# A change to a kernel

A Trainium2 kernel in raw Bass. Each change is traced through the code before it is run; then its result is given, and at the end why.

## The inputs

From the reference program:

~~~python
D_MODEL = 1024
BATCH = 1
SEQ = 512
DEPTH = 1
CHUNK = 128
SGU_HEADS = 8
SGU_HEAD_DIM = D_MODEL // SGU_HEADS
SGU_WIDTH = SGU_HEADS * SGU_HEAD_DIM
POOL_WINDOWS = (2, 4, 8, 16)
POOL_GROUPS = len(POOL_WINDOWS)
POOL_WIDTH = D_MODEL
POOL_GROUP_DIM = POOL_WIDTH // POOL_GROUPS
N_BRANCHES = 2
SPLIT_SGU = 2 * SGU_WIDTH
SPLIT_POOL = SPLIT_SGU + POOL_WIDTH
IN_WIDTH = SPLIT_POOL + N_BRANCHES * D_MODEL
N_EXPERTS = 16
N_EXPERT_GROUPS = 4
EXPERTS_PER_GROUP = N_EXPERTS // N_EXPERT_GROUPS
TOP_K = 2
D_EXPERT = D_MODEL // 2
N_MOD = 6
EPS = 1e-6
kernel_name = 'hybrid_sgu_pool_grouped_moe_adaln'
_drawn_inputs = setup_inputs
def setup_inputs(seed: int = 0) -> dict:
    key = jax.random.key(seed)
    ks = jax.random.split(key, 24)
    f32 = jnp.float32
    nrm = lambda k, shape, s: jax.random.normal(k, shape, f32) * s
    L, D = DEPTH, D_MODEL
    return {
        'x': nrm(ks[0], (BATCH, SEQ, D), 1.0),
        'c': nrm(ks[1], (BATCH, D), 1.0),
        'w_ada': nrm(ks[2], (L, D, N_MOD * D), 0.5 * D ** -0.5),
        'b_ada': nrm(ks[3], (L, N_MOD * D), 0.02),
        'norm_mix_g': 1.0 + nrm(ks[4], (L, D), 0.02),
        'w_in': nrm(ks[5], (L, D, IN_WIDTH), D ** -0.5),
        'v_norm_g': 1.0 + nrm(ks[6], (L, SGU_WIDTH), 0.02),
        'sgu_w': nrm(ks[7], (L, SGU_HEADS, CHUNK, CHUNK), CHUNK ** -0.5),
        'sgu_b': 1.0 + nrm(ks[8], (L, SGU_HEADS, CHUNK), 0.1),
        'pool_w': nrm(ks[9], (L, POOL_GROUPS, POOL_GROUP_DIM, POOL_GROUP_DIM), POOL_GROUP_DIM ** -0.5),
        'pool_scale': 1.0 + nrm(ks[10], (L, POOL_WIDTH), 0.1),
        'w_branch_a': nrm(ks[11], (L, SGU_WIDTH, D), SGU_WIDTH ** -0.5),
        'w_branch_b': nrm(ks[12], (L, POOL_WIDTH, D), POOL_WIDTH ** -0.5),
        'w_out': nrm(ks[13], (L, D, D), D ** -0.5),
        'norm_ffn_g': 1.0 + nrm(ks[14], (L, D), 0.02),
        'router_w': nrm(ks[15], (D, N_EXPERTS), D ** -0.5),
        'router_bias': nrm(ks[16], (N_EXPERTS,), 0.01),
        'w_exp_gate': nrm(ks[17], (L, N_EXPERTS, D, D_EXPERT), D ** -0.5),
        'w_exp_up': nrm(ks[18], (L, N_EXPERTS, D, D_EXPERT), D ** -0.5),
        'w_exp_down': nrm(ks[19], (L, N_EXPERTS, D_EXPERT, D), D_EXPERT ** -0.5),
        'final_norm_g': 1.0 + nrm(ks[20], (D,), 0.02),
    }
def setup_inputs(seed=0):
    import zlib
    import numpy as np
    out = dict(_drawn_inputs(seed))
    spreads = {}
    factors = {'norm_mix_g': 6.159,
     'v_norm_g': 17.753,
     'final_norm_g': 8.116,
     'norm_ffn_g': 8.0,
     'router_bias': 4.248}
    for name, (base, spread) in spreads.items():
        noise = np.random.default_rng([zlib.crc32(name.encode()), seed]).standard_normal(out[name].shape)
        drawn = base * np.exp(spread * noise) if base else spread * noise
        out[name] = jnp.asarray(drawn.astype(out[name].dtype))
    for name, factor in factors.items():
        out[name] = (out[name] * factor).astype(out[name].dtype)
    return out
~~~

## The kernel

This version passes the check below. Parts that the changes do not touch are left out, as marked.

~~~python
from contextlib import ExitStack
import concourse.bass as bass
from concourse import mybir
F32 = mybir.dt.float32
F32R = mybir.dt.float32r
I32 = mybir.dt.int32
ALU = mybir.AluOpType
ACT = mybir.ActivationFunctionType
AX_X = mybir.AxisListType.X
ds = bass.ds
P = 128
SEQ = 512
NT = SEQ // P
D = 1024
ND = D // P
NH = 8
E = 16
# ... lines 18 to 21 left out
EPS = 1e-6
CH = 2048
CC = CH // ND
RING_A = 4
RING = 6
V0, U0, P0, G0, O0 = 0, 4, 8, 12, 28
M0 = 32
# ... lines 29 to 32 left out
TILES_MAX = E + 8
SKIP = 5000
def tokens_moe_kernel(nc, A, out):
# ... lines 36 to 43 left out
    x_rows = A["x"][0].rearrange("(t p) d -> p t d", p=P)
# ... lines 45 to 50 left out
    with ctx:
        def sb(name, shape, dt=F32):
            return ctx.enter_context(nc.sbuf_tensor(name, shape, dt))
        def sem(name):
            return ctx.enter_context(nc.semaphore(name))
        ps = ctx.enter_context(nc.psum_tensor("ps", [P, 8, 512], F32))
        raw = sb("raw", [P, RING, CH])
        wsplit = sb("wsplit", [P, RING, 2, CH], F32R)
        mx = sb("mx", [P, NT * D])
        tmp = sb("tmp", [P, 2 * D])
        ident = sb("ident", [P, P])
        ones = sb("ones", [P, P])
        before = sb("before", [P, P])
        iota1 = sb("iota1", [P, P])
        router = sb("router", [P, ND, E])
        cols = sb("cols", [P, 48])
        c_silu = sb("c_silu", [P, ND])
# ... lines 68 to 74 stand in the diff
        pos1 = sb("pos1", [P, NT, E])
        info = sb("info", [P, NT, E, 3])
        base = sb("base", [P, TILES_MAX])
        expert_of = sb("expert_of", [P, 32], I32)
        row_w = sb("row_w", [P, TILES_MAX])
        row_dest = sb("row_dest", [P, TILES_MAX], I32)
        tok_idx = sb("tok_idx", [P, 1], I32)
        dest_now = sb("dest_now", [P, 1], I32)
        iota_i = sb("iota_i", [P, P], I32)
        tok_i = sb("tok_i", [P, NT], I32)
        tok_f = sb("tok_f", [P, NT])
        with nc.sbuf_tensor("hT", [P, 2, ND, SEQ], F32R) as hT:
# ... lines 87 to 95 left out
        hf = raw[:, 4:6, :].rearrange("p s (t d) -> p (s t) d", d=D)
        shf, gff = raw[:, 0, 0:D], raw[:, 0, D:2 * D]
        ya = wsplit[:, 2:4, :, :].rearrange("p s a (b n) -> p s (a b) n", n=SEQ)
        yb = wsplit[:, 4:6, :, :].rearrange("p s a (b n) -> p s (a b) n", n=SEQ)
        wnat = tmp[:, D:2 * D]
# ... lines 101 to 108 left out
        gf = tmp[:, D:2 * D]
        hfT = work[:, 0:2 * D].rearrange("p (b k m) -> p b k m", b=2, m=P)
# ... lines 111 to 114 left out
        x_in = [sem(f"x_in{t}") for t in range(NT)]
        wnat_in, bsb_in, router_in, bb_in = map(sem, ("wnat_in", "bsb_in", "router_in", "bb_in"))
        bias_in, wpool_in, gff_in, x_again = map(sem, ("bias_in", "wpool_in", "gff_in", "x_again"))
        landed = [sem(f"landed{s}") for s in range(RING)]
        hi_ready, lo_ready, chunk_used, ada_used, ada_step = map(
            sem, ("hi_ready", "lo_ready", "chunk_used", "ada_used", "ada_step"))
        consts, pool_step, causal, cols_t, cols_ready, c_ready = map(
            sem, ("consts", "pool_step", "causal", "cols_t", "cols_ready", "c_ready"))
        maccb_zero, mod_used, mod_row_ready = map(sem, ("maccb_zero", "mod_used", "mod_row_ready"))
        ws_t, ws_ready, squares, xhat_ready, xT_t, mod_mm, mod_ready, gain_ready = map(
            sem, ("ws_t", "ws_ready", "squares", "xhat_ready", "xT_t", "mod_mm", "mod_ready", "gain_ready"))
        h_aff, h_hi, h_lo = map(sem, ("h_aff", "h_hi", "h_lo"))
        chain = sem("chain")
        v_gelu, v_centred, v_square, v_ready, u_ready = map(
            sem, ("v_gelu", "v_centred", "v_square", "v_ready", "u_ready"))
        s_mm, ya_f, ya_hi, ya_lo = map(sem, ("s_mm", "ya_f", "ya_hi", "ya_lo"))
        zp_read, pooled_ready, mix_mm, yb_hi, yb_lo = map(
            sem, ("zp_read", "pooled_ready", "mix_mm", "yb_hi", "yb_lo"))
# ... lines 133 to 140 stand in the diff
        silu_ready, a_ready, a_trans, aT_hi, aT_lo, y_ready, dest_ready, scattered = map(
# ... lines 142 to 147 stand in the diff
        merged = u
        z, win_a, win_b = (mx[:, i * (16 + SEQ):(i + 1) * (16 + SEQ)] for i in range(3))
        pooled = mx[:, 2048:4096].rearrange("p (b k n) -> p b k n", b=2, k=2)
        sig_a = tmp[:, 0:D].rearrange("p (b n) -> p b n", b=2)
        sig_b = tmp[:, D:2 * D].rearrange("p (b n) -> p b n", b=2)
        at = [0]
        def small(n):
# ... lines 155 to 161 stand in the diff
        r_ge, r_gt = (small(NT * E * EG).rearrange("p (g a b) -> p g a b", a=EG, b=EG) for _ in range(2))
        r_cnt, r_x, r_x2, r_x3, r_cum = (small(E) for _ in range(5))
        r_le = small(8 * E).rearrange("p (k e) -> p k e", k=8)
        r_8, r_8b = small(8), small(8)
        sub_ready = sem("sub_ready")
        def mix_hi(act, activation, i):
            for j in range(2):
                m = 2 * (3 - i) + j
                act.wait_ge(mix_mm, 2 * i + j + 1)
                activation(yb[:, 0, m, :], ps[:, 2 * i + j, :], ACT.Copy,
                           scale=cols[:, 24 + m:25 + m]).then_inc(yb_hi, 1)
        def mix_lo(dve, V, i):
            for j in range(2):
                m = 2 * (3 - i) + j
                dve.wait_ge(yb_hi, 2 * i + j + 1)
                V.scalar_tensor_tensor(out=yb[:, 1, m, :], in0=ps[:, 2 * i + j, :], scalar=cols[:, 24 + m:25 + m],
                                       in1=yb[:, 0, m, :].bitcast(F32), op0=ALU.mult,
                                       op1=ALU.subtract).then_inc(yb_lo, 1)
        def turned(act, activation, t):
            act.wait_ge(hf_t, t + 1)
            if t >= 2:
# ... lines 183 to 196 stand in the diff
            return r % RING_A, 16 * (r // RING_A + 1)
        def wait_reg(engine, semaphore, value, least=1):
            if not isinstance(value, int):
                value = engine.to_reg(value)
# ... lines 201 to 203 left out
        def _(sp):
            def load(slot, src, k):
                sp.dma_start(raw[:, slot, :].rearrange("p (k n) -> p k n", k=k), src).then_inc(landed[slot], 16)
            for i, name in enumerate(("c", "norm_mix_g", "v_norm_g", "pool_scale")):
                sp.dma_start(rows_c[8 * i:8 * i + 8, :],
                            A[name].rearrange("a (k p) -> (a k) p", p=P)).then_inc(rows_in, 16)
            sp.dma_start(rows_c[32:48, :],
                         A["b_ada"][:, 0:2 * D].rearrange("a (k p) -> (a k) p", p=P)).then_inc(rows_in, 16)
            def first_used(r):
                sp.wait_ge(mod_used if r % 2 else ada_used, r // 2 + 1)
            for r in range(RAW_ADA):
# ... lines 215 to 220 stand in the diff
                else:
                    sp.wait_ge(lo_ready, n - RING_A + 1)
                if n < U0:
                    half, kh = n // 2, n % 2
                    load(n % RING_A, w_in[:, 4 * kh:4 * kh + 4, D + half * 512:D + half * 512 + 512], 4)
                elif n < P0:
                    load(n % RING_A, w_in[:, :, (n - U0) * CC:(n - U0 + 1) * CC], ND)
# ... lines 228 to 230 left out
            sp.wait_ge(s_mm, NH)
            sp.dma_start(raw[:, 4, :].rearrange("p (a n) -> p a n", n=256),
                         A["pool_w"][0].rearrange("g (k p) n -> p (g k) n", p=P)).then_inc(wpool_in, 16)
            with sp.Fori(0, 4) as q:
                for j, (w, c0) in enumerate(((w_in, 3 * D), (w_a, 0), (w_in, 4 * D), (w_b, 0))):
                    wait_reg(sp, lo_ready, q * 4 + (P0 + 1 + j))
                    wait_reg(sp, ada_used, q * 4 + (1 + j))
                    load(j, w[:, :, ds(q * CC + c0, CC)], ND)
                for j in range(4):
                    wait_reg(sp, lo_ready, q * 4 + (G0 + 1 + j))
# ... lines 241 to 247 stand in the diff
            sp.wait_ge(lo_ready, O0 + 1)
            sp.dma_start(gff, A["norm_ffn_g"][0].partition_broadcast(P)).then_inc(gff_in, 16)
            for c in range(2):
                sp.wait_ge(lo_ready, M0 - 1 + c)
                load(c + 2, w_gate[0, :, 4 * c:4 * c + 4, :], 4)
            for t in range(NT):
                sp.wait_ge(hf_ready, t + 1)
                sp.dma_start(hf_out[:, t, :], hf[:, t, :]).then_inc(hf_saved, 16)
            sp.wait_ge(hf_saved, 16 * NT)
            sp.wait_ge(hf_t, NT)
            for c in range(2):
                load(c + 4, w_up[0, :, 4 * c:4 * c + 4, :], 4)
            def weights(i, e, e_prev):
                for c in range(RING):
                    wait_reg(sp, lo_ready, i * 6 + (30 + c - 5))
# ... lines 263 to 272 left out
            tiles = sp.value_load(expert_of[0:1, 31:32], min_val=0, max_val=7) + E
# ... lines 274 to 290 left out
        def _(pool):
# ... lines 292 to 310 left out
            g.tensor_copy(tok_f[:, :], tok_i[:, :]).then_inc(consts, 1)
            pool.wait_ge(wnat_in, 16)
            w_ihj = wnat.rearrange("p (h j) -> p h j", h=NH)
            g.affine_select(out=w_ihj, in_=w_ihj, compare_op=ALU.is_ge, fill=0.0, base=0,
                            pattern=[[0, NH], [-1, P]], channel_multiplier=1).then_inc(causal, 1)
            pool.wait_ge(mix_mm, NH)
            g.memset(macc_b, 0.0).then_inc(maccb_zero, 1)
            pool.wait_ge(maccb_zero, 1)
            pool.dma_start(macc_b[0:1, :], A["b_ada"][:, 2 * D:6 * D]).then_inc(bb_in, 16)
            def gather(j):
                wait_reg(pool, idx_ready, j + 1)
# ... lines 322 to 324 left out
                                     bounds_check=SEQ - 1, oob_is_err=False).then_inc(gathered, 16)
            def scatter(j):
                wait_reg(pool, y_ready, j + 1)
                wait_reg(pool, dest_ready, j + 1)
# ... lines 329 to 334 stand in the diff
                gather(j)
            scatter(0)
            gather(3)
# ... lines 338 to 340 left out
            pool.wait_ge(tiles_ready, 1)
            tiles = pool.value_load(expert_of[0:1, 31:32], min_val=0, max_val=7) + E
            with pool.Fori(14, tiles - 1) as i:
                scatter(i - 1)
                gather(i + 2)
            scatter(tiles - 2)
# ... lines 347 to 359 stand in the diff
                    act.wait_ge(chunk_used, used)
                A_(wsplit[:, n, 0, :], raw[:, slot, :], ACT.Copy).then_inc(hi_ready, 1)
            act.wait_ge(cols_ready, 1)
            A_(c_silu[:, :], cols[:, 0:ND], ACT.Silu).then_inc(c_ready, 1)
            for t in range(NT):
                act.wait_ge(x_in[t], 16)
                if t:
                    act.wait_ge(squares, t)
                A_(raw[:, 5, 0:D], x_tiles[:, t, :], ACT.Square, accum_out=stats[:, t:t + 1]).then_inc(squares, 1)
            act.wait_ge(ws_t, 1)
            A_(wsT, ps[:, 5:7, :].rearrange("p b n -> p (b n)"), ACT.Copy).then_inc(ws_ready, 1)
            for i in range(RAW_ADA // 2):
# ... lines 372 to 374 left out
                A_(mod_row, ps[0:1, 7, CC:2 * CC], ACT.Copy).then_inc(mod_row_ready, 1)
# ... lines 376 to 418 left out
            with act.Fori(0, 4) as q:
                def hi_next(j):
                    act.wait_ge(landed[(j + 1) % 4], (q * 2 + (RAW_G // 4 + 1 + (2 if j == 3 else 0))) * 16)
                    act.wait_ge(chunk_used, q * 4 + (G0 + j))
                    A_(wsplit[:, (j + 1) % 2, 0, :], raw[:, (j + 1) % 4, :], ACT.Copy).then_inc(hi_ready, 1)
                hi_next(0)
                act.wait_ge(chunk_used, q * 4 + (G0 + 1))
                for b in range(2):
                    A_(sig_a[:, b, :], ps[:, b, :], ACT.Sigmoid).then_inc(gate_ready, 1)
                hi_next(1)
                hi_next(2)
                act.wait_ge(chunk_used, q * 4 + (G0 + 3))
                for b in range(2):
                    A_(sig_b[:, b, :], ps[:, 4 + b, :], ACT.Sigmoid).then_inc(gate_ready, 1)
                hi_next(3)
            act.wait_ge(chunk_used, G0 + 15)
            act.wait_ge(merge_b, ND)
# ... lines 436 to 446 stand in the diff
            turned(act, A_, NT - 1)
# ... lines 448 to 454 stand in the diff
                   ACT.Copy).then_inc(hg_hi, 1)
            def silu(i, gate_used):
# ... lines 457 to 468 stand in the diff
            def tile(i, gate_used):
                def hi_c(c):
                    act.wait_ge(landed[c], (i + (2, 2, 3, 3, 2, 2)[c] + (13 if c < 4 else 0)) * 16)
                    act.wait_ge(chunk_used, i * 6 + (31 + c))
                    A_(wsplit[:, c, 0, :], raw[:, c, :], ACT.Copy).then_inc(hi_ready, 1)
                hi_c(0)
                hi_c(1)
                silu(i, gate_used)
                hi_c(2)
                hi_c(3)
                rows_hi(i + 1)
                hi_c(4)
                hi_c(5)
                a_hi(i)
# ... lines 483 to 505 stand in the diff
        @block.vector
        def _(dve):
            V = nc.vector
            steps = [0]
            def step(ins):
                steps[0] += 1
                ins.then_inc(chain, 1)
            def done():
                dve.wait_ge(chain, steps[0])
            def lo(n, slot):
                V.tensor_tensor(wsplit[:, n, 1, :], raw[:, slot, :], wsplit[:, n, 0, :].bitcast(F32),
                                ALU.subtract).then_inc(lo_ready, 1)
            def lo_n(n, slot):
                dve.wait_ge(hi_ready, n + 1)
                lo(split_slot(n), slot)
            def inv_rms(col, n):
                m, yv, sq = stats[:, col:col + n], nrm[:, 0:n], nrm[:, NT:NT + n]
                yi, mi = nrm[:, 0:n].bitcast(I32), m.bitcast(I32)
                step(V.tensor_scalar(m, m, 1.0 / D, EPS, ALU.mult, ALU.add))
                done()
                step(V.tensor_scalar(yi, mi, 1, None, ALU.logical_shift_right))
                done()
                step(V.tensor_scalar(yi, yi, -1.0, float(0x5F3759DF), ALU.mult, ALU.add))
                done()
                for last in (False, False, True):
                    step(V.tensor_tensor(sq, yv, yv, ALU.mult))
                    done()
                    step(V.scalar_tensor_tensor(out=sq, in0=sq, scalar=-0.5, in1=m, op0=ALU.mult, op1=ALU.mult))
# ... lines 534 to 539 stand in the diff
                    ins = V.scalar_tensor_tensor(out=acc, in0=raw[:, slot, k * CC:(k + 1) * CC],
                                                 scalar=c_silu[:, k:k + 1], in1=acc, op0=ALU.mult, op1=ALU.add)
                    if k < ND - 1:
                        ins.then_inc(ada_step, 1)
                        dve.wait_ge(ada_step, a * (ND - 1) + (k + 1))
# ... lines 545 to 549 left out
            for i in range(RAW_ADA // 2):
# ... lines 551 to 555 left out
                V.tensor_reduce(macc_a[:, i * CC:(i + 1) * CC], ada_prod.rearrange("p k n -> p n k"), AX_X,
                                ALU.add).then_inc(ada_used, 1)
# ... lines 558 to 690 left out
            for b in range(4):
                dve.wait_ge(row_mm, b + 1)
                dst = gm if b < 2 else shf
                V.tensor_copy(dst[:, (b % 2) * 512:(b % 2) * 512 + 512], ps[:, 4 + b, :]).then_inc(row_ready, 1)
            lo_n(O0 + 1, 1)
            dve.wait_ge(gff_in, 16)
            for b in range(4):
# ... lines 698 to 702 left out
                else:
                    ins = V.tensor_copy(gf[:, c], ps[:, 4 + b, :])
                ins.then_inc(row_ready, 1)
            lo_n(O0 + 2, 2)
            dve.wait_ge(x_again, 16)
            dve.wait_ge(row_ready, 8)
            def residual(t, half):
                b = 4 * half + t
                step(V.tensor_tensor(ps[:, b, :], ps[:, b, :], gm[:, half * 512:half * 512 + 512], ALU.mult))
# ... lines 712 to 741 stand in the diff
            done()
            V.tensor_tensor(r_d3, lg, r_4.unsqueeze(2).broadcast_to(te), ALU.subtract).then_inc(sub_ready, 1)
            dve.wait_ge(expd, 1)
            step(V.tensor_reduce(r_4, r_p3, AX_X, ALU.add))
# ... lines 746 to 748 left out
            step(V.tensor_tensor(r_p3, r_p3, r_4.unsqueeze(2).broadcast_to(te), ALU.mult))
# ... lines 750 to 782 left out
            V.tensor_tensor(r_m.rearrange("p (g e) -> p g e", e=EG), top_g,
                            r_gr.unsqueeze(2).broadcast_to(ge3), ALU.mult).then_inc(mask_ready, 1)
            dve.wait_ge(mask_ready, 1)
            step(V.tensor_tensor(r_p, r_p, r_m, ALU.mult))
            step(V.tensor_tensor(r_d3, r_m3, iota1[:, 0:E].unsqueeze(1).broadcast_to(te), ALU.mult))
            done()
            step(V.tensor_reduce(r_4, r_p3, AX_X, ALU.add))
            step(V.tensor_reduce(r_4b, r_d3, AX_X, ALU.max))
# ... lines 791 to 798 stand in the diff
            dve.wait_ge(pos_mm, 1)
            step(V.scalar_tensor_tensor(out=pos1[:, :, :], in0=ps[:, 2, 0:NT * E].rearrange("p (t e) -> p t e", t=NT),
                                        scalar=1.0, in1=r_m3, op0=ALU.add, op1=ALU.mult))
            step(V.tensor_copy(r_cnt, ps[:, 2, NT * E:NT * E + E]))
            done()
            def select(j, e):
                dve.wait_ge(idx_mm, j)
                for t in range(NT):
                    ins = V.tensor_scalar(sel[:, t, :], iota1[:, :], base[:, ds(j, 1)], pos1[:, t, ds(e, 1)],
# ... lines 808 to 853 left out
            V.tensor_copy(expert_of[:, 31:32], r_cum[:, E - 1:E]).then_inc(tiles_ready, 1)
            dve.wait_ge(tiles_ready, 1)
            def hidden(i, up_used):
                dve.wait_ge(silu_ready, i + 1)
                dve.wait_ge(chunk_used, up_used)
                dve.wait_ge(a_trans, i)
                V.tensor_tensor(a_t, ps[:, 1, :], act_g, ALU.mult).then_inc(a_ready, 1)
# ... lines 861 to 863 left out
                                aT[:, 0, :, :].rearrange("p k m -> p (k m)").bitcast(F32),
                                ALU.subtract).then_inc(aT_lo, 1)
            def destination(j):
# ... lines 867 to 873 stand in the diff
                lo_c(0)
                lo_c(1)
                select(i + 2, e2)
                lo_c(2)
                hidden(i, up_used)
                lo_c(3)
                rows_lo(i + 1)
                lo_c(4)
                lo_c(5)
                if prev:
# ... lines 884 to 914 stand in the diff
                nc.tensor.matmul(out, w_hi, m_hi_, start=first, stop=False)
                nc.tensor.matmul(out, w_hi, m_lo_, start=False, stop=False)
                return nc.tensor.matmul(out, w_lo, m_hi_, start=False, stop=last)
            pe.wait_ge(consts, 1)
            pe.wait_ge(rows_in, 80)
            nc.tensor.transpose(ps[:, 7, 32:80], rows_c, ident[0:48, 0:48]).then_inc(cols_t, 1)
            def mod_row_products(i):
# ... lines 922 to 928 left out
                for k in range(ND):
                    mm = nc.tensor.matmul(ps[0:1, 7, CC:2 * CC], c_silu[:, k:k + 1],
                                          raw[:, r % RING_A, k * CC:(k + 1) * CC], start=(k == 0), stop=(k == ND - 1))
                mm.then_inc(mod_used, 1)
            def mod_columns(i):
# ... lines 934 to 939 left out
                for m in range(2):
                    mm = nc.tensor.matmul(ps[:, 7, 4 * i + 2 + m:4 * i + 3 + m], mod_row[:, m * P:(m + 1) * P],
                                          ones[0:1, 0:1], start=True, stop=True)
                mm.then_inc(mod_mm, 1)
            def x_turn(k):
                for t in range(NT):
                    mm = nc.tensor.transpose(ps[:, k, t * P:(t + 1) * P], x_tiles[:, t, k * P:(k + 1) * P],
# ... lines 947 to 950 left out
            for h in range(NH):
                mm = nc.tensor.transpose(ps[:, 5 + h // 4, (h % 4) * P:(h % 4 + 1) * P], wnat[:, h * P:(h + 1) * P],
# ... lines 953 to 969 left out
            def wblock(s, part, k, width):
                return wsplit[:, s, part, k * width:(k + 1) * width]
            def by_token(n, stationary, bank):
                s, kh = split_slot(n), n % 2
                for t in range(NT):
                    for k in range(4):
                        kk = 4 * kh + k
                        if n == V0 and t == 0:
                            pe.wait_ge(h_lo, k + 1)
# ... lines 979 to 986 stand in the diff
                    for k in range(ND):
                        col = k * CC + m * P
                        w_hi, w_lo = wsplit[:, s, 0, col:col + P], wsplit[:, s, 1, col:col + P]
                        mm = three(ps[:, bank + m, :], w_hi, w_lo, moving[:, 0, k, :], moving[:, 1, k, :],
                                   k == 0, k == ND - 1)
                mm.then_inc(chunk_used, 1)
            for n in range(V0, U0):
                pe.wait_ge(lo_ready, n + 1)
                if n:
                    pe.wait_ge(h_lo, ND)
                by_token(n, hT, 4 * (n // 2))
            for n in range(U0, P0):
                pe.wait_ge(lo_ready, n + 1)
# ... lines 1000 to 1006 left out
            for h in range(NH):
                pe.wait_ge(u_ready, h + 1)
                for c in range(NT):
                    mm = nc.tensor.matmul(ps[:, h, c * P:(c + 1) * P], v[:, c * D + h * P:c * D + (h + 1) * P],
                                          wsT[:, h * P:(h + 1) * P], start=True, stop=True)
                mm.then_inc(s_mm, 1)
            def mix(i):
# ... lines 1014 to 1016 left out
                for dj in range(2):
                    for k in range(2):
                        col = (2 * g + k) * 256 + dj * P
                        mm = nc.tensor.matmul(ps[:, 2 * i + dj, :], raw[:, 4, col:col + P], pooled[:, i % 2, k, :],
                                              start=(k == 0), stop=(k == 1))
                    mm.then_inc(mix_mm, 1)
            for n in range(P0, G0):
                pe.wait_ge(lo_ready, n + 1)
# ... lines 1025 to 1030 left out
            pe.wait_ge(ya_lo, NH)
            with pe.Fori(0, 4) as q:
                for j in range(4):
                    pe.wait_ge(lo_ready, q * 4 + (G0 + j + 1))
                    pe.wait_ge(yb_lo, 2 * j + 2)
                    by_feature(j % 2, (hT, ya, hT, yb)[j], 2 * j)
# ... lines 1037 to 1059 stand in the diff
                if t:
                    pe.wait_ge(hfT_ready, t)
                for k in range(ND):
                    mm = nc.tensor.transpose(ps[:, k // 4, (k % 4) * P:(k % 4 + 1) * P], hf[:, t, k * P:(k + 1) * P],
                                             ident[:, :])
# ... lines 1065 to 1080 stand in the diff
                pe.wait_ge(idx_ready, j)
                for t in range(NT):
                    mm = nc.tensor.matmul(ps[:, 7, 0:3], sel[:, t, :],
                                          info[:, t, ds(e, 1), :].rearrange("p a n -> p (a n)"),
                                          start=(t == 0), stop=(t == NT - 1))
                mm.then_inc(idx_mm, 1)
            def turn(j):
                pe.wait_ge(gathered, j * 16 + 16)
                pe.wait_ge(hg_lo, j)
                for k in range(ND):
                    mm = nc.tensor.transpose(ps[:, 2 + k // 4, (k % 4) * P:(k % 4 + 1) * P],
                                             hg[:, k * P:(k + 1) * P], ident[:, :])
                mm.then_inc(hg_t, 1)
            def gate_up(i, first_chunk, slot0):
                pe.wait_ge(hg_lo, i + 1)
                for c in range(4):
                    pe.wait_ge(lo_ready, first_chunk + (c + 1))
                    for k in range(4):
                        kk = 4 * (c % 2) + k
                        mm = three(ps[:, c // 2, :], hgT[:, 0, kk, :], hgT[:, 1, kk, :],
                                   wblock(slot0 + c, 0, k, 512), wblock(slot0 + c, 1, k, 512), kk == 0, kk == ND - 1)
                    mm.then_inc(chunk_used, 1)
            def down(i, first_chunk):
                pe.wait_ge(aT_lo, i + 1)
                pe.wait_ge(y_ready, i)
                for c in range(2):
                    pe.wait_ge(lo_ready, first_chunk + (c + 1))
                    for k in range(2):
                        for half in range(2):
                            w = 2 * k + half
                            mm = three(ps[:, 5 + half, :], aT[:, 0, 2 * c + k, :], aT[:, 1, 2 * c + k, :],
# ... lines 1112 to 1114 left out
            def turn_hidden(i):
                pe.wait_ge(a_ready, i + 1)
                pe.wait_ge(aT_lo, i)
                for k in range(NF):
                    mm = nc.tensor.transpose(ps[:, 4, k * P:(k + 1) * P], a_t[:, k * P:(k + 1) * P], ident[:, :])
# ... lines 1120 to 1127 left out
            def tile(i, e2):
                gate_up(i, i * 6 + 30, 0)
                turn(i + 1)
                down(i - 1, i * 6 + 34)
                turn_hidden(i)
                index(i + 2, e2)
# ... lines 1134 to 1137 left out
            tiles = pe.value_load(expert_of[0:1, 31:32], min_val=0, max_val=7) + E
            with pe.Fori(14, tiles - 1) as i:
                e2 = pe.value_load(expert_of[0:1, ds(i + 2, 1)], min_val=0, max_val=E - 1)
# ... lines 1141 to 1163 left out
~~~

## The check

Each version is built for the chip and then run in the instruction-level simulator with its race detector on. The run must end, and the outputs must be finite and agree with the reference within bounds. A version can fail by a data race, a semaphore race, a deadlock, NaN or inf, wrong values, a read of memory that it has not written, or a refusal by the build. The simulator fills memory that was never written with NaN and refuses most reads of bytes that still belong to an earlier tile.

## Change 1, to the kernel above

~~~diff
--- before.py
+++ after.py
@@ -68,7 +68,7 @@
         mod_cols = sb("mod_cols", [P, 16])
         gain = sb("gain", [P, ND])
         stats = sb("stats", [P, 32])
-        nrm = sb("nrm", [P, 2 * NT])
+        nrm = sb("nrm", [P, 2 * NT + 1])
         inv_count = sb("inv_count", [P, 16])
         bias_row = sb("bias_row", [P, E])
         order = sb("order", [P, 2, EG, EG])
@@ -133,8 +133,8 @@
         gate_ready, merge_a, merge_t, merge_b, m_hi, m_lo = map(
             sem, ("gate_ready", "merge_a", "merge_t", "merge_b", "m_hi", "m_lo"))
         row_mm, row_ready, o_tile, x2_half = map(sem, ("row_mm", "row_ready", "o_tile", "x2_half"))
-        sq2, hf_ready, hf_saved, hf_t, hfT_ready, logits_mm, expd, mask_ready, pos_mm, tiles_ready = map(
-            sem, ("sq2", "hf_ready", "hf_saved", "hf_t", "hfT_ready", "logits_mm", "expd", "mask_ready",
+        sq2, hf_scaled, hf_ready, hf_saved, hf_t, hfT_ready, logits_mm, expd, mask_ready, pos_mm, tiles_ready = map(
+            sem, ("sq2", "hf_scaled", "hf_ready", "hf_saved", "hf_t", "hfT_ready", "logits_mm", "expd", "mask_ready",
                   "pos_mm", "tiles_ready"))
         sel_ready, idx_mm, idx_ready, gathered, hg_t, hg_hi, hg_lo = map(
             sem, ("sel_ready", "idx_mm", "idx_ready", "gathered", "hg_t", "hg_hi", "hg_lo"))
@@ -142,6 +142,7 @@
             sem, ("silu_ready", "a_ready", "a_trans", "aT_hi", "aT_lo", "y_ready", "dest_ready", "scattered"))
         gfin_in, fin_x, fin_sq, fin_n, fin_ready, out_done = map(
             sem, ("gfin_in", "fin_x", "fin_sq", "fin_n", "fin_ready", "out_done"))
+        y_sum = sem("y_sum")
         y_in = [sem(f"y_in{t}") for t in range(NT)]
         x_tiles = mx[:, :].rearrange("p (t d) -> p t d", t=NT)
         u = mx[:, :].rearrange("p (m n) -> p m n", n=SEQ)
@@ -155,7 +156,9 @@
             at[0] += n
             return rt[:, at[0] - n:at[0]]
         te_view = lambda a: a.rearrange("p (t e) -> p t e", t=NT)
-        r_d, r_p, r_sel, r_top, r_m = (small(NT * E) for _ in range(5))
+        r_d, r_p, r_sel, r_top = (small(NT * E) for _ in range(4))
+        r_m_all = small((NT + 1) * E)
+        r_m = r_m_all[:, 0:NT * E]
         r_d3, r_p3, r_sel3, r_m3 = map(te_view, (r_d, r_p, r_sel, r_m))
         r_4, r_4b, r_4c = (small(NT) for _ in range(3))
         r_gs, r_gr = small(NT * EG), small(NT * EG)
@@ -183,14 +186,16 @@
                 act.wait_ge(logits_mm, t - 1)
             activation(hfT[:, t % 2, :, :].rearrange("p k m -> p (k m)"), ps[:, 0:2, :].rearrange("p b n -> p (b n)"),
                        ACT.Copy).then_inc(hfT_ready, 1)
-        def final(dve, V, step, inv_rms, t):
+        def final(dve, V, inv_rms_1, t):
             dve.wait_ge(fin_sq, t + 1)
-            inv_rms(28 + t, 1)
+            inv_rms_1(28 + t)
             dve.wait_ge(gfin_in, 16)
             V.scalar_tensor_tensor(out=x_tiles[:, t, :], in0=x_tiles[:, t, :], scalar=stats[:, 28 + t:29 + t],
                                    in1=gfin, op0=ALU.mult, op1=ALU.mult).then_inc(fin_ready, 1)
         block = ctx.enter_context(nc.Block())
         def split_slot(n):
+            if n == M0 - 1:
+                return 4
             return n % 2 if n < M0 else (n - M0 + 2) % RING
         def raw_place(n):
             r = RAW_V + n if n < G0 else (RAW_O + n - O0 if n >= O0 else None)
@@ -215,6 +220,12 @@
                 if r >= RING_A:
                     first_used(r - RING_A)
                 load(r % RING_A, w_ada[:, :, r * CC:(r + 1) * CC], ND)
+                if r == 1:
+                    for t in range(NT):
+                        sp.dma_start(x_tiles[:, t, :], x_rows[:, t, :]).then_inc(x_in[t], 16)
+                if r == 3:
+                    sp.dma_start(wnat.rearrange("p (h j) -> p h j", h=NH),
+                                 A["sgu_w"][0].rearrange("h i j -> i h j")).then_inc(wnat_in, 16)
             for n in range(V0, G0):
                 if n < RING_A:
                     first_used(RING_A + n)
@@ -241,7 +252,7 @@
                     load(j, w_ada[:, :, ds(q * (4 * CC) + (2 * D + j * CC), CC)], ND)
             for j in range(4):
                 sp.wait_ge(ada_used, RAW_ADA // 2 + 12 + j + 1)
-                half, kh = j // 2, j % 2
+                half, kh = j % 2, j // 2
                 load(j, w_out[:, 4 * kh:4 * kh + 4, half * 512:half * 512 + 512], 4)
             sp.wait_ge(m_lo, ND)
             sp.dma_start(mx[:, :].rearrange("p (t d) -> p t d", t=NT), x_rows).then_inc(x_again, 16)
@@ -329,6 +340,10 @@
                 g.indirect_dma_start(out=y_dram, out_offset=bass.IndirectOffsetOnAxis(ap=dest_now[:, 0:1], axis=0),
                                      in_=y, in_offset=None, bounds_check=2 * SEQ,
                                      oob_is_err=False).then_inc(scattered, 16)
+            pool.wait_ge(row_ready, 4)
+            for t in range(NT):
+                pool.wait_ge(hf_scaled, t + 1)
+                g.tensor_tensor(hf[:, t, :], hf[:, t, :], shf, ALU.add).then_inc(hf_ready, 1)
             pool.wait_ge(hf_saved, 16 * NT)
             pool.wait_ge(logits_mm, NT)
             for j in range(3):
@@ -347,13 +362,12 @@
             scatter(tiles - 1)
             wait_reg(pool, gathered, tiles * 16 + 16)
             wait_reg(pool, scattered, tiles * 16)
+            for t in range(NT):
+                pool.wait_ge(y_in[t], 16)
+                g.tensor_tensor(raw[:, t, 0:D], raw[:, t, 0:D], raw[:, t, D:2 * D], ALU.add).then_inc(y_sum, 1)
         @block.scalar
         def _(act):
             A_ = nc.scalar.activation
-            for t in range(NT):
-                act.dma_start(x_tiles[:, t, :], x_rows[:, t, :]).then_inc(x_in[t], 16)
-            act.dma_start(wnat.rearrange("p (h j) -> p h j", h=NH),
-                          A["sgu_w"][0].rearrange("h i j -> i h j")).then_inc(wnat_in, 16)
             def hi(n, slot, count, used=None):
                 act.wait_ge(landed[slot], count)
                 if used is not None:
@@ -436,11 +450,11 @@
             for k in range(ND):
                 A_(hT[:, 0, k, :], merged[:, k, :], ACT.Copy).then_inc(m_hi, 1)
             for n in range(O0 + 1, O0 + 4):
-                hi(n % 2, *raw_place(n), n - 1)
+                hi(split_slot(n), *raw_place(n), min(n - 1, O0 + 1))
             for c in range(2):
                 hi(c + 2, c + 2, 16 * (RAW_O // 4 + 2), G0 + 16)
             for t in range(NT):
-                act.wait_ge(x2_half, NT + t + 1)
+                act.wait_ge(x2_half, 2 * t + 2)
                 A_(hf[:, t, :], x_tiles[:, t, :], ACT.Square, accum_out=stats[:, 24 + t:25 + t]).then_inc(sq2, 1)
                 if t:
                     turned(act, A_, t - 1)
@@ -448,7 +462,7 @@
             act.wait_ge(sub_ready, 1)
             A_(r_p, r_d, ACT.Exp).then_inc(expd, 1)
             for c in range(2):
-                hi(c + 4, c + 4, 16, G0 + 16)
+                hi(c + 4, c + 4, 16, M0)
             def rows_hi(j):
                 act.wait_ge(hg_t, j + 1)
                 A_(hgT[:, 0, :, :].rearrange("p k m -> p (k m)"), ps[:, 2:4, :].rearrange("p b n -> p (b n)"),
@@ -457,12 +471,6 @@
                 act.wait_ge(chunk_used, gate_used)
                 act.wait_ge(a_ready, i)
                 A_(act_g, ps[:, 0, :], ACT.Silu).then_inc(silu_ready, 1)
-            def results(j, used):
-                act.wait_ge(chunk_used, used)
-                act.wait_ge(idx_ready, j + 1)
-                act.wait_ge(scattered, j * 16)
-                A_(y, ps[:, 5:7, :].rearrange("p b n -> p (b n)"), ACT.Copy,
-                   scale=row_w[:, ds(j, 1)]).then_inc(y_ready, 1)
             def a_hi(i):
                 act.wait_ge(a_trans, i + 1)
                 A_(aT[:, 0, :, :].rearrange("p k m -> p (k m)"), ps[:, 4, :], ACT.Copy).then_inc(aT_hi, 1)
@@ -483,23 +491,18 @@
             rows_hi(0)
             tile(0, M0 + 2)
             tile(1, 6 + 32)
-            results(0, 6 + 36)
             with act.Fori(2, 14) as i:
                 tile(i, i * 6 + 32)
-                results(i - 1, i * 6 + 36)
             act.wait_ge(tiles_ready, 1)
             tiles = act.value_load(expert_of[0:1, 31:32], min_val=0, max_val=7) + E
             with act.Fori(14, tiles - 1) as i:
                 tile(i, i * 6 + 32)
-                results(i - 1, i * 6 + 36)
             silu(tiles - 1, tiles * 6 + 26)
             for c in range(2):
                 act.wait_ge(landed[4 + c], tiles * 16 + 16)
                 act.wait_ge(chunk_used, tiles * 6 + (29 + c))
                 A_(wsplit[:, 4 + c, 0, :], raw[:, 4 + c, :], ACT.Copy).then_inc(hi_ready, 1)
             a_hi(tiles - 1)
-            results(tiles - 2, tiles * 6 + 30)
-            results(tiles - 1, tiles * 6 + 32)
             for t in range(NT):
                 act.wait_ge(fin_x, t + 1)
                 A_(raw[:, t, 0:D], x_tiles[:, t, :], ACT.Square, accum_out=stats[:, 28 + t:29 + t]).then_inc(fin_sq, 1)
@@ -534,6 +537,24 @@
                     done()
                     step(V.scalar_tensor_tensor(out=m if last else yv, in0=sq, scalar=1.5, in1=yv,
                                                 op0=ALU.add, op1=ALU.mult))
+                    done()
+            def inv_rms_1(col):
+                m, z = stats[:, col:col + 1], nrm[:, 0:1]
+                zi = z.bitcast(I32)
+                powers = [nrm[:, NT + j:NT + j + 1] for j in range(3)]
+                for j in range(3):
+                    f = 4.0 ** (3 - j)
+                    step(V.tensor_scalar(powers[j], m, f / D, f * EPS, ALU.mult, ALU.add))
+                done()
+                step(V.tensor_scalar(zi, powers[2].bitcast(I32), -0.5,
+                                     float(0x5F3759DF - (2 << 23) - (1 << 31)), ALU.mult, ALU.add))
+                done()
+                for j in range(3):
+                    step(V.scalar_tensor_tensor(out=nrm[:, 2 * NT:2 * NT + 1], in0=z, scalar=powers[j], in1=z,
+                                                op0=ALU.mult, op1=ALU.mult))
+                    done()
+                    step(V.scalar_tensor_tensor(out=m if j == 2 else z, in0=nrm[:, 2 * NT:2 * NT + 1],
+                                                scalar=-3.0, in1=z, op0=ALU.add, op1=ALU.mult))
                     done()
             def ada(acc, slot, a):
                 for k in range(ND):
@@ -712,30 +733,29 @@
                 done()
                 x_h = x_tiles[:, t, half * 512:half * 512 + 512]
                 V.tensor_tensor(x_h, ps[:, b, :], x_h, ALU.add).then_inc(x2_half, 1)
-            dve.wait_ge(chunk_used, O0 + 2)
-            for t in range(NT):
-                residual(t, 0)
-                if t == 0:
-                    lo_n(O0 + 3, 3)
             def normed(t):
                 dve.wait_ge(sq2, t + 1)
-                inv_rms(24 + t, 1)
-                step(V.scalar_tensor_tensor(out=hf[:, t, :], in0=x_tiles[:, t, :], scalar=stats[:, 24 + t:25 + t],
-                                            in1=gff, op0=ALU.mult, op1=ALU.mult))
-                done()
-                V.tensor_tensor(hf[:, t, :], hf[:, t, :], shf, ALU.add).then_inc(hf_ready, 1)
+                inv_rms_1(24 + t)
+                V.scalar_tensor_tensor(out=hf[:, t, :], in0=x_tiles[:, t, :], scalar=stats[:, 24 + t:25 + t],
+                                       in1=gff, op0=ALU.mult, op1=ALU.mult).then_inc(hf_scaled, 1)
+            lo_n(O0 + 3, 3)
             for c in range(2):
                 lo_n(M0 + c, c + 2)
             for t in range(NT):
-                if t < NT - 1:
-                    dve.wait_ge(o_tile, t + 1)
-                else:
-                    dve.wait_ge(chunk_used, M0)
-                residual(t, 1)
+                for half in range(2):
+                    if t < NT - 1:
+                        dve.wait_ge(o_tile, 2 * t + half + 1)
+                    else:
+                        dve.wait_ge(chunk_used, M0 - 1 + half)
+                    residual(t, half)
                 if t:
                     normed(t - 1)
             normed(NT - 1)
-            lg = ps[:, 3, 0:NT * E].rearrange("p (t e) -> p t e", t=NT)
+            dve.wait_ge(consts, 2)
+            step(V.tensor_scalar(r_4c, tok_f[:, :], 2.0, 1.0 - SKIP, ALU.mult, ALU.add))
+            step(V.tensor_copy(info[:, :, :, 0], tok_f[:, :].unsqueeze(2).broadcast_to([P, NT, E])))
+            step(V.memset(r_m_all[:, NT * E:], 0.0))
+            lg = ps[:, 4, 0:NT * E].rearrange("p (t e) -> p t e", t=NT)
             te = [P, NT, E]
             dve.wait_ge(logits_mm, NT)
             step(V.tensor_reduce(r_4, lg, AX_X, ALU.max))
@@ -791,8 +811,6 @@
             done()
             step(V.reciprocal(r_4, r_4))
             step(V.tensor_tensor(r_d3, r_d3, r_4b.unsqueeze(2).broadcast_to(te), ALU.is_equal))
-            step(V.tensor_scalar(r_4c, tok_f[:, :], 2.0, 1.0 - SKIP, ALU.mult, ALU.add))
-            step(V.tensor_copy(info[:, :, :, 0], tok_f[:, :].unsqueeze(2).broadcast_to(te)))
             done()
             step(V.tensor_tensor(info[:, :, :, 1], r_p3, r_4.unsqueeze(2).broadcast_to(te), ALU.mult))
             step(V.tensor_tensor(info[:, :, :, 2], r_d3, r_4c.unsqueeze(2).broadcast_to(te), ALU.add))
@@ -867,7 +885,14 @@
                 dve.wait_ge(idx_ready, j + 1)
                 dve.wait_ge(scattered, j * 16)
                 V.tensor_copy(dest_now[:, :], row_dest[:, ds(j, 1)]).then_inc(dest_ready, 1)
-            def tile(i, e2, up_used, prev):
+            def results(j, used):
+                dve.wait_ge(chunk_used, used)
+                dve.wait_ge(idx_ready, j + 1)
+                dve.wait_ge(scattered, j * 16)
+                V.scalar_tensor_tensor(out=y, in0=ps[:, 5:7, :].rearrange("p b n -> p (b n)"),
+                                       scalar=row_w[:, ds(j, 1)], in1=gf, op0=ALU.mult,
+                                       op1=ALU.mult).then_inc(y_ready, 1)
+            def tile(i, e2, up_used, prev, down_used=None):
                 def lo_c(c):
                     dve.wait_ge(hi_ready, i * 6 + (37 + c))
                     lo(c, c)
@@ -884,31 +909,31 @@
                     destination(i - 1)
                 a_lo(i)
                 indices(i + 2)
+                if prev:
+                    results(i - 1, down_used)
             tile(0, 2, M0 + 4, False)
-            tile(1, 3, 6 + 34, True)
+            tile(1, 3, 6 + 34, True, 6 + 36)
             with dve.Fori(2, 14) as i:
-                tile(i, i + 2, i * 6 + 34, True)
+                tile(i, i + 2, i * 6 + 34, True, i * 6 + 36)
             tiles = dve.value_load(expert_of[0:1, 31:32], min_val=0, max_val=7) + E
             with dve.Fori(14, tiles - 1) as i:
                 e2 = dve.value_load(expert_of[0:1, ds(i + 2, 1)], min_val=0, max_val=E - 1)
-                tile(i, e2, i * 6 + 34, True)
+                tile(i, e2, i * 6 + 34, True, i * 6 + 36)
             hidden(tiles - 1, tiles * 6 + 28)
             for c in range(2):
                 dve.wait_ge(hi_ready, tiles * 6 + (31 + c))
                 lo(4 + c, 4 + c)
             destination(tiles - 2)
             a_lo(tiles - 1)
+            results(tiles - 2, tiles * 6 + 30)
             destination(tiles - 1)
-            for t in range(NT):
-                dve.wait_ge(y_in[t], 16)
-                step(V.tensor_tensor(raw[:, t, 0:D], raw[:, t, 0:D], raw[:, t, D:2 * D], ALU.add))
-                done()
-                step(V.tensor_tensor(raw[:, t, 0:D], raw[:, t, 0:D], gf, ALU.mult))
-                done()
+            results(tiles - 1, tiles * 6 + 32)
+            for t in range(NT):
+                dve.wait_ge(y_sum, t + 1)
                 V.tensor_tensor(x_tiles[:, t, :], x_tiles[:, t, :], raw[:, t, 0:D], ALU.add).then_inc(fin_x, 1)
                 if t:
-                    final(dve, V, step, inv_rms, t - 1)
-            final(dve, V, step, inv_rms, NT - 1)
+                    final(dve, V, inv_rms_1, t - 1)
+            final(dve, V, inv_rms_1, NT - 1)
         @block.tensor
         def _(pe):
             def three(out, w_hi, w_lo, m_hi_, m_lo_, first, last):
@@ -979,8 +1004,6 @@
                         mm = three(ps[:, bank + t, :],
                                    stationary[:, 0, kk, t * P:(t + 1) * P], stationary[:, 1, kk, t * P:(t + 1) * P],
                                    wblock(s, 0, k, 512), wblock(s, 1, k, 512), kk == 0, kk == ND - 1)
-                    if n == O0 + 3 and t < NT - 1:
-                        mm.then_inc(o_tile, 1)
                 mm.then_inc(chunk_used, 1)
             def by_feature(s, moving, bank):
                 for m in range(2):
@@ -1037,23 +1060,40 @@
             def row(b, bank):
                 nc.tensor.matmul(ps[:, bank, :], ones[:, :], macc_b[:, b * 512:(b + 1) * 512],
                                  start=True, stop=True).then_inc(row_mm, 1)
+            def out_tile(n, t):
+                s, half, kh = split_slot(n), (n - O0) % 2, (n - O0) // 2
+                for k in range(4):
+                    kk = 4 * kh + k
+                    mm = three(ps[:, 4 * half + t, :], hT[:, 0, kk, t * P:(t + 1) * P], hT[:, 1, kk, t * P:(t + 1) * P],
+                               wblock(s, 0, k, 512), wblock(s, 1, k, 512), kk == 0, kk == ND - 1)
+                return mm
             pe.wait_ge(ada_used, RAW_ADA // 2 + 16)
             pe.wait_ge(merge_b, ND)
             for b in range(4):
                 row(b, 4 + b)
-            for n in range(O0, M0):
-                pe.wait_ge(lo_ready, n + 1)
-                if n == O0 + 1:
+            pe.wait_ge(lo_ready, O0 + 1)
+            pe.wait_ge(m_lo, 4)
+            for t in range(NT):
+                if t == 2:
                     pe.wait_ge(row_ready, 4)
                     for b in range(4):
                         row(4 + b, 4 + b)
-                if n == O0:
-                    pe.wait_ge(m_lo, 4)
-                if n == O0 + 1:
-                    pe.wait_ge(m_lo, ND)
-                if n == O0 + 2:
-                    pe.wait_ge(row_ready, 8)
-                by_token(n, hT, 4 * ((n - O0) // 2))
+                mm = out_tile(O0, t)
+            mm.then_inc(chunk_used, 1)
+            pe.wait_ge(lo_ready, O0 + 2)
+            pe.wait_ge(row_ready, 8)
+            for t in range(NT):
+                mm = out_tile(O0 + 1, t)
+            mm.then_inc(chunk_used, 1)
+            pe.wait_ge(lo_ready, O0 + 3)
+            pe.wait_ge(m_lo, ND)
+            for t in range(NT):
+                mm = out_tile(O0 + 2, t)
+                mm.then_inc(o_tile if t < NT - 1 else chunk_used, 1)
+                if t == 0:
+                    pe.wait_ge(lo_ready, O0 + 4)
+                mm = out_tile(O0 + 3, t)
+                mm.then_inc(o_tile if t < NT - 1 else chunk_used, 1)
             pe.wait_ge(router_in, 16)
             for t in range(NT):
                 pe.wait_ge(hf_ready, t + 1)
@@ -1065,16 +1105,14 @@
                 mm.then_inc(hf_t, 1)
                 pe.wait_ge(hfT_ready, t + 1)
                 for k in range(ND):
-                    mm = nc.tensor.matmul(ps[:, 3, t * E:(t + 1) * E], hfT[:, t % 2, k, :], router[:, k, :],
+                    mm = nc.tensor.matmul(ps[:, 4, t * E:(t + 1) * E], hfT[:, t % 2, k, :], router[:, k, :],
                                           start=(k == 0), stop=(k == ND - 1))
                 mm.then_inc(logits_mm, 1)
             pe.wait_ge(mask_ready, 1)
-            for t in range(NT + 1):
-                o = ps[:, 2, t * E:(t + 1) * E]
-                for b in range(t):
-                    mm = nc.tensor.matmul(o, ones[:, :], r_m[:, b * E:(b + 1) * E], start=(b == 0), stop=(b == NT - 1))
-                if t < NT:
-                    nc.tensor.matmul(o, before[:, :], r_m[:, t * E:(t + 1) * E], start=(t == 0), stop=True)
+            nc.tensor.matmul(ps[:, 2, 0:(NT + 1) * E], before[:, :], r_m_all, start=True, stop=False)
+            for t in range(1, NT + 1):
+                mm = nc.tensor.matmul(ps[:, 2, t * E:(NT + 1) * E], ones[:, :], r_m_all[:, 0:(NT + 1 - t) * E],
+                                      start=False, stop=(t == NT))
             mm.then_inc(pos_mm, 1)
             def index(j, e):
                 pe.wait_ge(sel_ready, j + 1)
~~~

### Trace

1. Diff in order.
   - `nrm` grows to 9 columns. New semaphores `hf_scaled`, `y_sum`.
   - `r_m` becomes the first 64 columns of an 80-column `r_m_all` in `rt`.
   - `final` takes `inv_rms_1`. `split_slot(31)` = 4.
   - SP takes the `x_in` and `wnat_in` loads from ACT. The `w_out` chunk order is swapped.
   - GpSimd adds `shf` to `hf`, and later adds the two `y` halves.
   - ACT: new `hi` counts, `x2_half` counts, `results` removed.
   - DVE: `inv_rms_1`, residuals by (t, half), early `r_4c`/`info`/memset, logits read from bank 4, `results` with `gf`.
   - PE: `out_tile`, earlier rows, interleaved chunks 30/31, logits to bank 4, new position matmuls.

2. Space and names. Printed tensors: raw 49152, wsplit 98304, mx 16384, tmp 8192, hT 32768, five [P,P] tensors 2560, smaller ones about 2732 with `nrm` at 36. The sum is about 210092 bytes against about 208 KiB, so 4 bytes more fit unless the unprinted lines allocate much. The `small` calls shown total 320+12+32+512+80+128+16 = 1100 columns, now 1116. The size and place of `rt` are left out. The 11 semaphore names match 11 targets.

3. SP loads. The x tiles go out at r=1 and `wnat` at r=3, both before `first_used(r - RING_A)` first runs at r=4. No DVE or PE wait on x can therefore hold them back. ACT issued them at time zero, so a later load only delays the consumers behind `x_in[t]` and `wnat_in`. Closed.

4. Chunk order. `half, kh = j % 2, j // 2` on SP and `(n - O0) % 2, (n - O0) // 2` in `out_tile` agree: 28=(h0,k0), 29=(h1,k0), 30=(h0,k1), 31=(h1,k1). Chunks 28 and 29 read hT parts 0..3, covered by `m_lo` 4. Chunk 30 waits `m_lo` 8. Banks are 4*half+t. `start` is true only at kk=0, in chunks 28/29, and `stop` at kk=7, so each bank holds one group.

5. Is wsplit slot 4 free for chunk 31? It holds part of `yb`, last read at chunk_used 28. `hi` waits `min(30, 29)` = 29. Chunk 30 goes to slot 0 at 29, after chunk 28. Chunk 29 goes to slot 1 at 28. Chunk 34 reuses slot 4, and `hi(c + 4, c + 4, 16, M0)` waits for 32. In tile 0, `hi_c(0)` waits 31, which is chunk 30 finished; `hi_c(4)` waits 35, chunk 34 finished. Closed.

6. Rows inside chunk 28. At t=2 PE waits `row_ready` 4. DVE reaches it after row_mm 1..4, issued before chunk 28. Rows 4..7 then overwrite banks 4..7, already copied. Chunk 29 waits `row_ready` 8, so those banks are copied again first. DVE needs `lo_n(29)` and `gff_in` in between: `hi(29)` wants chunk_used 28 and gff wants lo_ready 29, neither of which waits on PE's t=2. No cycle.

7. Counts of the interleave. o_tile goes 1..6 for t=0..2, and DVE waits 2t+half+1. chunk_used is 30 after chunk 29, then 31 and 32 at t=3; DVE waits 31 and 32. DVE runs `lo_n(31)`, `lo_n(32)`, `lo_n(33)` first. SP loads the last two at lo_ready 31 and 32, and `hi(31)` needs only chunk_used 29. PE's lo_ready 32 after the first tile is met. x2_half is 2t+2 after both halves.

8. Can PE's hf transposes hit banks DVE still reads? hf_ready 1 follows hf_scaled 1, which follows `residual(1, 1)`, so banks 0, 1, 4, 5 are finished. Transposes use 0 and 1, logits bank 4. DVE may still be in 2, 3, 6, 7. The Trainium skill's PSUM page puts a collision at the same bank and quadrant, and its TensorE page calls DVE strict FIFO. Bank 3 would have collided, bank 4 does not. `lg` reads bank 4 after logits_mm 4; `turn_hidden(0)` rewrites it only after DVE's a_ready.

9. GpSimd on `hf`. It waits `row_ready` 4 for `shf` and hf_scaled t+1 for the tile, with SBUF operands only. SP and PE both wait hf_ready. raw slot 0, holding shf and gff, is reloaded after `hf_saved` 64, which follows all four adds. ACT's square t+1 comes before `turned(t)`, so `normed` never waits on a turn that needs it.

10. `inv_rms_1`. Powers are 64v, 16v, 4v in columns 4..6, z in 0, scratch in 8. The seed is magic minus half the bits of 4v, minus 2<<23 (divide by 4), minus 2^31 (sign bit): -rsqrt(64v). Each step (p z² - 3) z is -2 times a Newton step: +rsqrt(16v), -rsqrt(4v), +rsqrt(v). The seed's rounding at magnitude about 1.6e9 is about 128 integer steps, far under the seed's own error. `done()` stands between dependent ops. Correct.

11. Early writes. `consts` must reach 2. The print shows one increment at `tok_f`; the lines before it are left out, so a first increment for PE's `consts` 1 cannot be confirmed or denied. `info[..., 0]` has its own tensor. `r_4c` and the memset tail go into `rt` before logits_mm; whether `rt` shares bytes with `hfT`, or left-out lines reuse `r_4c`, is not printed.

12. Positions. The first matmul covers 80 columns, with zeros in the fifth block, and sets their bits. For t=1, blocks 1..4 gain blocks 0..3; for t=4, block 4 gains block 0. Block b gets all earlier blocks, and block 4 the totals. Same result as before.

13. `results` on DVE. Tile 1: `results(0)` waits chunk_used 42, which is 36 + 4 gate/up + 2 down. It stands after `a_lo(1)`, whose transpose PE issues after `down(0)`. `down(1)` in tile 2 waits y_ready 1, given at the end of tile 1. Scatter(i-1) then gather(i+2) finds idx_ready i+3 already given by `indices(i+2)`. Middle trip i=5: `results(4)` waits 66 and scattered 64, from y_ready 4 one tile earlier. At the end `results(tiles - 2)` precedes `destination(tiles - 1)`, which needs scatter tiles-2. No cycle. Folding `gf` into each row equals scaling the sum.

14. Final sum. GpSimd waits `y_in[t]`, adds, and increments `y_sum`; DVE reads after it, and ACT overwrites raw only after `fin_x`. Closed.

15. Weighing. No printed line gives a fault. The riskiest new access is PE writing banks 0, 1 and 4 while DVE still runs residuals, closed by `pe.wait_ge(hf_ready, t + 1)` behind `hf_scaled`. The residue is unprinted: the count of `consts` (a hang if one) and the place of `rt`. The forecast is a pass.

Verdict before the run: it passes the check (chance of passing: 80 in 100).

### Result

The version passed the check.

## Why change 1 passed

A near version failed with a data race:

~~~text
PsumBankConflict: PSUM bank conflict (core 0): PE WRITE(ps) and the earlier DVE READ(ps) both use PSUM bank 3, partitions 0-31, and nothing orders them: the earlier instruction is DVE instruction #389 and engine PE is only synchronized with DVE instructions through #372.
Prior Instruction I-1745 : DVE TensorTensor wait:S[chain]>=112 out=[dt.float32@mx_set+3072:[[4096, 128], [1, 512]]] in=[dt.float32@ps_set+1536:[[4096, 128], [1, 512]], dt.float32@mx_set+3072:[[4096, 128], [1, 512]]] op=AluOpType.add  update:S[x2_half]++1
[cut]
~~~

From that version to this one:

~~~diff
--- before.py
+++ after.py
@@ -221,4 +221,10 @@
                     first_used(r - RING_A)
                 load(r % RING_A, w_ada[:, :, r * CC:(r + 1) * CC], ND)
+                if r == 1:
+                    for t in range(NT):
+                        sp.dma_start(x_tiles[:, t, :], x_rows[:, t, :]).then_inc(x_in[t], 16)
+                if r == 3:
+                    sp.dma_start(wnat.rearrange("p (h j) -> p h j", h=NH),
+                                 A["sgu_w"][0].rearrange("h i j -> i h j")).then_inc(wnat_in, 16)
             for n in range(V0, G0):
                 if n < RING_A:
@@ -363,8 +369,4 @@
         def _(act):
             A_ = nc.scalar.activation
-            for t in range(NT):
-                act.dma_start(x_tiles[:, t, :], x_rows[:, t, :]).then_inc(x_in[t], 16)
-            act.dma_start(wnat.rearrange("p (h j) -> p h j", h=NH),
-                          A["sgu_w"][0].rearrange("h i j -> i h j")).then_inc(wnat_in, 16)
             def hi(n, slot, count, used=None):
                 act.wait_ge(landed[slot], count)
@@ -754,5 +756,5 @@
             step(V.tensor_copy(info[:, :, :, 0], tok_f[:, :].unsqueeze(2).broadcast_to([P, NT, E])))
             step(V.memset(r_m_all[:, NT * E:], 0.0))
-            lg = ps[:, 3, 0:NT * E].rearrange("p (t e) -> p t e", t=NT)
+            lg = ps[:, 4, 0:NT * E].rearrange("p (t e) -> p t e", t=NT)
             te = [P, NT, E]
             dve.wait_ge(logits_mm, NT)
@@ -1104,5 +1106,5 @@
                 pe.wait_ge(hfT_ready, t + 1)
                 for k in range(ND):
-                    mm = nc.tensor.matmul(ps[:, 3, t * E:(t + 1) * E], hfT[:, t % 2, k, :], router[:, k, :],
+                    mm = nc.tensor.matmul(ps[:, 4, t * E:(t + 1) * E], hfT[:, t % 2, k, :], router[:, k, :],
                                           start=(k == 0), stop=(k == ND - 1))
                 mm.then_inc(logits_mm, 1)
~~~

The likeliest break was PE starting the router work while DVE still drains the output banks. In the new order DVE runs both halves of tiles 0 and 1 before `normed(0)`. The first `hf_scaled`, and through GpSimd the first `hf_ready`, therefore follows the last reads of banks 0, 4, 1 and 5 only. Banks 2, 6, 3 and 7 may still be in use. After `pe.wait_ge(hf_ready, t + 1)` at t=0, the transposes write banks 0 and 1, and `ps[:, 4, t * E:(t + 1) * E]` takes the logits. All three are drained.

The near version put the logits in `ps[:, 3, ...]`. Its message names DVE reading `ps_set+1536`, which is bank 3, and writing `mx_set+3072`, which is the tile 3, half 0 add of `residual`. The PE instruction is not printed. It is likely the first logits matmul. Only the two bank lines, moved from 3 to 4, bear on this; `lg` moves with the matmul.

The kernel before the change could use bank 3, because its first loop ran `residual(t, 0)` for all four tiles before any `normed`.

The deciding rule is the PSUM skill page's: PE and DVE accesses to one bank and quadrant must be ordered. The message enforces the same. The near version on a chip is not run.

The trace in hindsight. Step 8 decided it: it listed banks 0, 1, 4, 5 as finished, 2, 3, 6, 7 as open, and said "Bank 3 would have collided, bank 4 does not", which is the near version's fault.

Step 10 is false in "at magnitude about 1.6e9". With v near 1 the constant is about -5.67e8 and half the bits of 4v about 5.41e8, so the result is near 1.11e9 in size. The fp32 spacing there is still 128, so the conclusion stands.

Step 11 rested on left-out lines. The pass shows that `consts` reaches 2, and that the early writes into `rt` did no harm in the simulator. Step 2 left the size of `rt` open; the build found room.

To carry over. When a per-tile drain of PSUM banks is reordered so that PE may start after the first tiles, list which banks the awaited semaphore proves drained, and check every bank that PE then writes, small outputs such as logits included.
